# A change to a kernel

A Trainium2 kernel in raw Bass. Each change is traced through the code before it is run; then its result is given, and at the end why.

## The inputs

From the reference program:

~~~python
D_MODEL = 1024
BATCH = 1
SEQ = 512
DEPTH = 1
D_MIX = D_MODEL
HGRN_HEADS = 4
HGRN_HEAD_DIM = 128
D_HGRN = HGRN_HEADS * HGRN_HEAD_DIM
HGRN_CHUNK = 64
TMLP_GROUPS = 4
TMLP_GROUP_DIM = 128
D_TMLP = TMLP_GROUPS * TMLP_GROUP_DIM
TMLP_CHUNK = 128
D_IN = 4 * D_HGRN + 2 * D_TMLP
N_EXPERT_GROUPS = 4
EXPERTS_PER_GROUP = 8
N_EXPERTS = N_EXPERT_GROUPS * EXPERTS_PER_GROUP
TOP_K_IN_GROUP = 2
D_EXPERT = 256
RMS_EPS = 1e-6
LN_EPS = 1e-5
F_FLOOR = 1e-30
kernel_name = "hybrid_hgrn2_tokenmlp_hmoe"
_drawn_inputs = setup_inputs
def setup_inputs(seed: int = 0) -> dict:
    key = jax.random.key(seed)
    ks = jax.random.split(key, 20)
    f32 = jnp.float32
    nrm = lambda k, shape, scale: jax.random.normal(k, shape, f32) * scale
    gain = lambda k, shape: 1.0 + 0.05 * jax.random.normal(k, shape, f32)
    P = TMLP_CHUNK
    return {
        "x": jax.random.normal(ks[0], (BATCH, SEQ, D_MODEL), f32),
        "lb_logits": nrm(ks[1], (DEPTH, D_HGRN), 0.5),
        "norm_mix": gain(ks[2], (DEPTH, D_MODEL)),
        "w_in": nrm(ks[3], (DEPTH, D_MODEL, D_IN), D_MODEL ** -0.5),
        "hgrn_norm": gain(ks[4], (DEPTH, HGRN_HEAD_DIM)),
        "tmlp_ln_g": gain(ks[5], (DEPTH, D_TMLP)),
        "tmlp_ln_b": nrm(ks[6], (DEPTH, D_TMLP), 0.02),
        "w_spatial": nrm(ks[7], (DEPTH, TMLP_GROUPS, P, P), 0.5 * P ** -0.5),
        "b_spatial": 1.0 + nrm(ks[8], (DEPTH, TMLP_GROUPS, P), 0.05),
        "w_out": nrm(ks[9], (DEPTH, D_MIX, D_MODEL), D_MIX ** -0.5),
        "norm_ffn": gain(ks[10], (DEPTH, D_MODEL)),
        "w_router_group": nrm(ks[11], (DEPTH, D_MODEL, N_EXPERT_GROUPS), D_MODEL ** -0.5),
        "w_router_expert": nrm(ks[12], (DEPTH, D_MODEL, N_EXPERTS), D_MODEL ** -0.5),
        "w_gate": nrm(ks[13], (DEPTH, N_EXPERTS, D_MODEL, D_EXPERT), D_MODEL ** -0.5),
        "w_up": nrm(ks[14], (DEPTH, N_EXPERTS, D_MODEL, D_EXPERT), D_MODEL ** -0.5),
        "w_down": nrm(ks[15], (DEPTH, N_EXPERTS, D_EXPERT, D_MODEL), D_EXPERT ** -0.5),
        "norm_final": gain(ks[16], (D_MODEL,)),
    }
def setup_inputs(seed=0):
    import zlib
    import numpy as np
    out = dict(_drawn_inputs(seed))
    spreads = {}
    factors = {'tmlp_ln_g': 2.734, 'tmlp_ln_b': 5.56}
    for name, (base, spread) in spreads.items():
        noise = np.random.default_rng([zlib.crc32(name.encode()), seed]).standard_normal(out[name].shape)
        drawn = base * np.exp(spread * noise) if base else spread * noise
        out[name] = __import__('jax').numpy.asarray(drawn.astype(out[name].dtype))
    for name, factor in factors.items():
        out[name] = (out[name] * factor).astype(out[name].dtype)
    return out
~~~

## The kernel

This version passes the check below. Parts that the changes do not touch are left out, as marked.

~~~python
from contextlib import ExitStack
import concourse.bass as bass
from concourse import mybir
ALU = mybir.AluOpType
ACT = mybir.ActivationFunctionType
AX = mybir.AxisListType.X
F32 = mybir.dt.float32
F32R = mybir.dt.float32r
BF16 = mybir.dt.bfloat16
I32 = mybir.dt.int32
U32 = mybir.dt.uint32
P = 128
RMS_EPS = 1e-6
LN_EPS = 1e-5
F_FLOOR = 1e-30
SLOTS = 64
EMPTY = 4096
LOWEST = -3.0e38
def hybrid_trunk(nc, x, norm_mix, w_in, hgrn_norm, ln_g, ln_b, w_spatial, b_spatial, w_out,
                 norm_ffn, w_rg, w_re, w_gate, w_up, w_down, norm_final, out):
    T, D = x.shape
    NT, KD = T // P, D // P
    G = w_spatial.shape[0]
    C = w_spatial.shape[1]
    NG = w_rg.shape[1]
    NE = w_re.shape[1]
    EPG = NE // NG
    F = w_gate.shape[2]
    KF = F // P
    NL = NG + NE
    HALF = D // 2
    UNIT = 2 * P
    PAIRS = NE // 2
    ROUNDS = T // SLOTS
    LEVELS = C.bit_length() - 1
    assert G * C == HALF and C == P and F == 2 * P and NT == 4 and SLOTS * 2 == P
    assert w_in.shape[1] == 6 * HALF and PAIRS % 2 == 0
    expert_rows = nc.dram_tensor("expert_rows", (2 * T, D), F32, kind="Internal").ap()
    w_in_v = w_in.rearrange("(p k) e -> p k e", k=KD)
    w_out_v = w_out.rearrange("(p k) e -> p k e", k=KD)
    with ExitStack() as ctx:
        def sb(name, shape, dt=F32):
            return ctx.enter_context(nc.sbuf_tensor(name, shape, dt))
        def sem(name):
            return ctx.enter_context(nc.semaphore(name))
        x_sb = sb("x_sb", [P, NT, D])
        arena = sb("arena", [P, KD * T + 4 * KD * HALF + 3 * NT * D + G * T + 2 * HALF])
        arena_at = nc.lookup_mloc(arena).addr
        def at(name, first, shape, dt=F32):
            return nc.alloc_sbuf_tensor_at(name, shape, dt, offset=arena_at + 4 * first)
# ... lines 51 to 69 left out
        out_sb = at("out_sb", R3, [P, NT, D])
# ... lines 71 to 77 left out
        hT = a_hT[:, :].rearrange("p (k t) -> p k t", k=KD)
# ... lines 79 to 88 left out
        THIRD = 2
# ... lines 90 to 95 left out
        er = [er_sb[:, t] for t in range(NT)]
        ident = sb("ident", [P, P])
# ... lines 98 to 109 left out
        wr = sb("wr", [P, KD, NL])
        stat_x, stat_2, stat_f = (sb(n, [P, NT, 4]) for n in ("stat_x", "stat_2", "stat_f"))
# ... lines 112 to 122 left out
        rt_used = [0, G * T]
        def rt(half, *shape):
            n = 1
            for d in shape:
                n *= d
            v = rt_flat[:, rt_used[half]:rt_used[half] + n]
            rt_used[half] += n
            assert rt_used[half] <= (half + 1) * G * T
            if len(shape) == 2:
                return v.rearrange("p (a b) -> p a b", a=shape[0])
            if len(shape) == 3:
                return v.rearrange("p (a b c) -> p a b c", a=shape[0], b=shape[1])
            return v
        logits = rt(0, NT, NL)
        g_max = rt(0, NT, 1)
        g_pick = rt(0, NT, NG)
        g_hot = rt(0, NT, NG)
        e_log = rt(0, NT, NE)
        top8 = rt(0, NT, 8)
        idx8 = rt(0, NT, 8)
        rank_all = rt(0, NT, 2, NE)
        past = rt(0, NT * 2, ROUNDS - 1)
        round_of = rt(0, NT * 2)
        top_i = rt(1, NT, 2)
        g_exp = rt(1, NT, NG)
        g_sum = rt(1, NT)
        gap = rt(1, NT)
        egap = rt(1, NT)
        den = rt(1, NT)
        hot = rt(1, NT, 2, NE)
# ... lines 153 to 158 left out
        gain_fin = gain_ffn[:, :]
# ... lines 160 to 167 left out
        bank = ctx.enter_context(nc.psum_tensor("bank", [P, 8, HALF], F32))
# ... lines 169 to 216 left out
        x2_ms = sem("x2_ms")
        x2_sd = sem("x2_sd")
        h2_ready = sem("h2_ready")
        part_ready = [sem(f"h2_part{n}_ready") for n in range(3)]
        rest_ready = sem("h2_rest_ready")
        logit_done = sem("logits_done")
        r_dve = sem("router_dve")
        r_act = sem("router_act")
        rank_ops = sem("rank_ops")
        rank_done = sem("rank_done")
        steps_ready = sem("steps_ready")
        deal_ready = sem("deal_ready")
        round_ready = sem("round_ready")
# ... lines 230 to 241 left out
        hgT_d = sem("hgT_dve")
        gu_done = sem("gate_up_done")
        silu_done = sem("silu_done")
        hid_ready = sem("hid_ready")
        hidT_done = sem("hidT_done")
        hidT_ready = sem("hidT_ready")
        down_done = sem("down_done")
        yo_a = sem("yo_act")
        yo_d = sem("yo_dve")
        er_loaded = [sem(f"er_loaded{t}") for t in range(NT)]
        fin_loaded = sem("gain_fin_loaded")
        f_dve = sem("final_dve")
        f_y = sem("final_y")
        f_ss = sem("final_ss")
        f_ms = sem("final_ms")
        f_sd = sem("final_sd")
        f_out = sem("final_out")
        out_stored = sem("out_stored")
        s_dve = sem("dve_step")
        block = ctx.enter_context(nc.Block())
        SMALL = 8
        COL = [1, 0, 5, 2, 3, 4]
        UNITS_IN, UNITS = 12, 16
        NZ = 2 * NT + 8 * NT
        K_AT, UPDATE_AT, HEADS_AT = 33, 35, 37
        O_BANK, MIX_BANK = [7, 3, 4, 5], [0, 1, 2, 6]
        LEVEL_AT = [2 * NT + 1 + 3 * n for n in range(LEVELS + 1)]
        Z_BANKS = 3
        def more_steps(eng):
            return eng.value_load(steps[0:1, 0:1], min_val=0, max_val=(ROUNDS - 1) * PAIRS // 2)
        def double_steps(eng):
            return more_steps(eng) + PAIRS // 2
        def z_count(blk, t):
            return blk * NT + t + 1 if blk < 2 else 2 * NT + (blk - 2) * 2 * NT + NT + t + 1
        def unit_done(u):
            return 2 * (u + 1) if u < 4 else 2 * NT + (u - 3) * NT
        def pair_w(w, q):
            return w[q * 2:q * 2 + 2] if isinstance(q, int) else w[bass.ds(q * 2, 2)]
        def load_gate_up(sp, b, q):
            for g, w in enumerate((w_gate, w_up)):
                sp.dma_start(wgu[b][:, :, g, :],
                             pair_w(w, q).rearrange("e (p k) f -> p e (k f)", k=KD)).then_inc(wgu_loaded[b], 16)
        def load_down(sp, b, q):
            sp.dma_start(wd[b], pair_w(w_down, q).rearrange("e (p k) d -> p e (k d)", k=KF))\
              .then_inc(wd_loaded[b], 16)
        @block.sync
        def _(sp):
            for t in range(NT):
                sp.dma_start(x_sb[:, t, :], x[t * P:(t + 1) * P, :]).then_inc(s_x[t], 16)
            for u in range(UNITS):
                if u < UNITS_IN:
                    c0 = COL[u // 2] * HALF + (u % 2) * UNIT
                    src = w_in_v[:, :, c0:c0 + UNIT]
                else:
                    src = w_out_v[:, :, (u - UNITS_IN) * UNIT:(u - UNITS_IN + 1) * UNIT]
                if u >= 2:
                    sp.wait_ge(w_lo_ready, u - 1)
                sp.dma_start(w_raw[:, u % 2], src).then_inc(raw_loaded[u % 2], 16)
                if u == 3:
                    load_down(sp, 0, 0)
            sp.wait_ge(wo_done, 4 * NT)
            load_gate_up(sp, 0, 0)
            load_gate_up(sp, 1, 1)
            sp.wait_ge(logit_done, NT)
            load_down(sp, 1, 1)
            sp.wait_ge(part_ready[2], NT)
            load_gate_up(sp, THIRD, 2)
            sp.wait_ge(steps_ready, 1)
            n_double = double_steps(sp)
            sp.wait_ge(gu_done, 1)
            load_gate_up(sp, 0, 4)
            sp.wait_ge(down_done, 1)
            load_down(sp, 0, 2)
            sp.wait_ge(gu_done, 2)
            load_gate_up(sp, 1, 3)
            sp.wait_ge(down_done, 2)
            load_down(sp, 1, 3)
            sp.wait_ge(down_done, 3)
            load_down(sp, 0, 4)
            def refill(b, n, pair):
                sp.wait_ge(gu_done, n)
                load_gate_up(sp, b, pair)
                sp.wait_ge(down_done, n)
                load_down(sp, b, pair)
            with sp.Fori(2, n_double - 1) as m:
                refill(1, m * 2, (m % (PAIRS // 2)) * 2 + 1)
                refill(0, m * 2 + 1, ((m + 1) % (PAIRS // 2)) * 2)
            refill(1, n_double * 2 - 2, PAIRS - 1)
            for b in range(2):
                sp.wait_ge(scattered[b], n_double * 16)
            for t in range(NT):
                sp.dma_start(er[t], expert_rows[2 * t * P:2 * (t + 1) * P, :]
                             .rearrange("(p j) d -> p j d", j=2)).then_inc(er_loaded[t], 16)
            for t in range(NT):
                sp.wait_ge(f_out, t + 1)
                sp.dma_start(out[t * P:(t + 1) * P, :], out_sb[:, t, :]).then_inc(out_stored, 16)
            sp.wait_ge(out_stored, 16 * NT)
        @block.gpsimd
        def _(pool):
            made = [0]
            def step(ins):
                made[0] += 1
                ins.then_inc(s_cstep, 1)
                pool.wait_ge(s_cstep, made[0])
            step(pool.memset(ident[:, :], 0.0))
            pool.affine_select(out=ident[:, :], in_=ident[:, :], compare_op=ALU.not_equal, fill=1.0, base=0,
                               pattern=[[-1, P]], channel_multiplier=1).then_inc(s_const, 1)
            pool.wait_ge(w_hi_ready, 1)
# ... lines 350 to 374 left out
            pool.tensor_copy(wr[:, :, 0:NG], wr_g[:, :, :])
            pool.tensor_copy(wr[:, :, NG:NL], wr_e[:, :, :]).then_inc(s_const, 1)
            pool.wait_ge(ln_norm, NT)
            for t in range(NT):
# ... lines 379 to 398 left out
            def scatter(b, step_n, limit):
                pool.wait_ge(yo_a, step_n + 1)
                pool.wait_ge(yo_d, step_n + 1)
                src = tab[:, step_n:step_n + 1] if isinstance(step_n, int) else tab[:, bass.ds(step_n, 1)]
                pool.tensor_copy(cur[:, b:b + 1], src).then_inc(cur_ready, 1)
                pool.wait_ge(cur_ready, step_n + 1)
                pool.indirect_dma_start(
                    expert_rows, bass.IndirectOffsetOnAxis(ap=cur[:, b:b + 1], axis=0), yo[b], None,
                    bounds_check=limit(), oob_is_err=False).then_inc(scattered[b], 16)
            pool.wait_ge(tab_ready, 1)
            scatter(0, 0, lambda: 2 * T - 1)
            with pool.If(extra > 0):
                pool.wait_ge(tab_ready, ROUNDS)
            with pool.Fori(1, n_double) as m:
                scatter(1, m * 2 - 1, lambda: pool.snap(m + (2 * T - 1)))
                scatter(0, m * 2, lambda: pool.snap(m + 2 * T))
            scatter(1, n_double * 2 - 1, lambda: pool.snap(n_double + (2 * T - 1)))
        @block.scalar
        def _(act):
            act.dma_start(gain_mix[:, :], norm_mix.rearrange("(p k) -> p k", k=KD)).then_inc(s_gain, 16)
            loads = [(ws_raw[:, :, :], w_spatial.rearrange("g t s -> t g s")),
                     (bs_raw[:, :], b_spatial),
                     (gnorm[:, :], hgrn_norm.unsqueeze(0).to_broadcast([P, C])),
                     (lng[:, :], ln_g.unsqueeze(0).to_broadcast([P, HALF])),
# ... lines 423 to 427 left out
            for t in range(NT):
                act.wait_ge(s_x[t], 16)
                act.activation(junk[:, t, :], x_sb[:, t, :], ACT.Square, accum_out=stat_x[:, t, 0:1]).then_inc(x_ss, 1)
            act.wait_ge(x_ms, 1)
            act.activation(stat_x[:, :, 2], stat_x[:, :, 1], ACT.Sqrt).then_inc(x_sd, 1)
            for dst, src in loads:
                act.dma_start(dst, src).then_inc(s_small, 16)
            def split_high(u):
                act.wait_ge(raw_loaded[u % 2], 16 * (u // 2 + 1))
                if u >= UNITS_IN + 2:
                    act.wait_ge(wo_done, NT * (u - UNITS_IN - 1))
                elif u >= 2:
                    act.wait_ge(z_done, unit_done(u - 2))
                act.activation(w_hi[:, u % 2], w_raw[:, u % 2], ACT.Copy).then_inc(w_hi_ready, 1)
            split_high(0)
            act.wait_ge(s_gain, 16)
# ... lines 444 to 448 left out
            act.activation(wsT[:, :, :].rearrange("p g t -> p (g t)"), bank[:, 5, :], ACT.Copy)
            act.activation(bsT[:, :], bank[:, 6, 0:G], ACT.Copy).then_inc(wsT_ready, 1)
            def k_by_token():
                for h in range(G):
                    act.wait_ge(kt_done, h + 1)
                    act.activation(k_tok[:, h].rearrange("p c k -> p (c k)"), bank[:, 5 + h % 2, :], ACT.Copy)\
                       .then_inc(kt_ready, 1)
            def head_norms():
                for h in range(G):
                    act.wait_ge(o_done, h + 1)
                    if h >= 2:
                        act.wait_ge(o_ms, h - 1)
                    act.activation(squares[:, h % 2, :], bank[:, O_BANK[h], :], ACT.Square).then_inc(o_sq, 1)
                act.wait_ge(o_ms, G + 1)
                act.activation(o_r[:, :, :], o_ss[:, :, :], ACT.Sqrt).then_inc(o_sd, 1)
            split_high(1)
            for u in range(UNITS_IN):
# ... lines 466 to 468 left out
                if blk == 4 and u % 2 == 0:
                    act.wait_ge(bn_done, 1)
                    act.activation(ln_r[:, :], bn2[:, :, 1], ACT.Sqrt).then_inc(ln_sd, 1)
                for n in range(2 if blk < 2 else NT):
                    j = unit_done(u - 1) + n
# ... lines 474 to 477 left out
                    else:
# ... lines 479 to 481 left out
                        act.activation(dst, bank[:, j % Z_BANKS, 0:UNIT],
                                       (ACT.Gelu, ACT.Copy, ACT.Silu, ACT.Gelu)[blk - 2]).then_inc(z_out, 1)
                    if j == K_AT:
                        k_by_token()
# ... lines 486 to 488 left out
            for t in range(NT):
                act.wait_ge(yT_done, t + 1)
                act.activation(hi_T[:, :, t * P:(t + 1) * P],
                               bank[:, 2 * (t % 2):2 * (t % 2) + 2, :].rearrange("p a (k t) -> p (a k) t", t=P),
                               ACT.Copy).then_inc(yT_hi, 1)
            split_high(UNITS_IN + 2)
            split_high(UNITS_IN + 3)
            def mean_square(t):
                act.wait_ge(x2_ready, 3 * NT + t + 1)
                act.activation(junk[:, t, :], x_sb[:, t, :], ACT.Square, accum_out=stat_2[:, t, 0:1]).then_inc(x2_ss, 1)
                act.wait_ge(x2_ms, t + 1)
                act.activation(stat_2[:, t, 2:3], stat_2[:, t, 1:2], ACT.Sqrt).then_inc(x2_sd, 1)
            def h2T_out(t):
                act.wait_ge(h2T_done, t + 1)
                act.activation(hT[:, 0:4, t * P:(t + 1) * P],
                               bank[:, 2 * (t % 2), :].rearrange("p (k t) -> p k t", k=4), ACT.Copy).then_inc(h2T_a, 1)
            def part(n, t):
                act.wait_ge(rest_ready if n else h2_ready, t + 1)
                act.activation(h2_part[n][:, t, :], h2[:, t, :], ACT.Copy).then_inc(part_ready[n], 1)
            mean_square(0)
            for t in range(1, NT):
                mean_square(t)
                h2T_out(t - 1)
                part(0, t - 1)
            h2T_out(NT - 1)
            part(0, NT - 1)
            act.wait_ge(h2_ready, NT)
            act.dma_start(gain_fin, norm_final.unsqueeze(0).to_broadcast([P, D])).then_inc(fin_loaded, 16)
            for t in range(NT):
                part(1, t)
            act.wait_ge(r_dve, 1)
            act.activation(g_exp, g_exp, ACT.Exp).then_inc(r_act, 1)
            act.wait_ge(r_dve, 2)
            act.activation(egap, gap, ACT.Exp).then_inc(r_act, 1)
            act.wait_ge(steps_ready, 1)
            n_double = double_steps(act)
            def gathered_T(n):
                act.wait_ge(hgT_done, n)
                act.activation(hgT[:, 0:4, :], bank[:, 3, :].rearrange("p (k s) -> p k s", k=4), ACT.Copy)\
                   .then_inc(hgT_a, 1)
            def silu(n):
                act.wait_ge(gu_done, n)
                act.activation(silu_g, bank[:, 0, 0:F], ACT.Silu).then_inc(silu_done, 1)
            def hidden_T(n):
                act.wait_ge(hidT_done, n)
                act.activation(hidT, bank[:, 5, 0:F].rearrange("p (k s) -> p k s", k=KF), ACT.Copy)\
                   .then_inc(hidT_ready, 1)
            def rows_out(b, n, uses):
                act.wait_ge(down_done, n)
                if uses is not None:
                    act.wait_ge(scattered[b], uses)
                act.activation(yo[b][:, 0:HALF], bank[:, 1, :], ACT.Copy).then_inc(yo_a, 1)
            gathered_T(1)
            silu(1)
# ... lines 543 to 552 left out
            with act.Fori(1, n_double - 1) as i:
                for b in (1, 0):
                    o = 1 if b else 2
                    silu(i * 2 + (o + 1))
                    rows_out(1 - b, i * 2 + o, i * 16)
                    gathered_T(i * 2 + (o + 2))
                    hidden_T(i * 2 + (o + 1))
            silu(n_double * 2)
            rows_out(0, n_double * 2 - 1, n_double * 16 - 16)
            hidden_T(n_double * 2)
            rows_out(1, n_double * 2, n_double * 16 - 16)
            for t in range(NT):
                act.wait_ge(f_y, t + 1)
                act.activation(junk_last[:, t, :], x_sb[:, t, :], ACT.Square, accum_out=stat_f[:, t, 0:1])\
                   .then_inc(f_ss, 1)
                act.wait_ge(f_ms, t + 1)
                act.activation(stat_f[:, t, 2:3], stat_f[:, t, 1:2], ACT.Sqrt).then_inc(f_sd, 1)
        @block.vector
        def _(dve):
            n_link = [0]
            def link(ins):
                n_link[0] += 1
                ins.then_inc(s_dve, 1)
                dve.wait_ge(s_dve, n_link[0])
            dve.memset(tab[:, :], EMPTY)
            dve.wait_ge(x_ss, NT)
            dve.tensor_scalar(stat_x[:, :, 1], stat_x[:, :, 0], 1.0 / D, RMS_EPS, ALU.mult, ALU.add).then_inc(x_ms, 1)
            dve.wait_ge(x_sd, 1)
            link(dve.reciprocal(stat_x[:, :, 3], stat_x[:, :, 2]))
            for t in range(NT):
                dve.tensor_scalar(y_sb[:, t, :], x_sb[:, t, :], stat_x[:, t, 3:4], None, ALU.mult)\
                   .then_inc(xn_ready, 1)
            def split_low(u):
                dve.wait_ge(w_hi_ready, u + 1)
                dve.tensor_tensor(w_lo[:, u % 2], w_raw[:, u % 2], w_hi[:, u % 2].bitcast(F32), ALU.subtract)\
                   .then_inc(w_lo_ready, 1)
# ... lines 589 to 600 left out
            def merge(n, h):
                j = 1 << (n - 1)
                f = fT[:, h, :].rearrange("p (b two j) -> p b two j", two=2, j=j)
                dve.wait_ge(decayed, n * G + h + 1)
                dve.tensor_tensor(f[:, :, 1, j - 1], f[:, :, 1, j - 1], f[:, :, 0, j - 1],
                                  ALU.mult).then_inc(f_merged, 1)
# ... lines 607 to 702 left out
            for g in range(G):
                dve.wait_ge(mixed_done, g + 1)
                u = y_sb[:, :, HALF + g * C:HALF + (g + 1) * C]
                dve.scalar_tensor_tensor(out=u, in0=bank[:, MIX_BANK[g], :].rearrange("p (n c) -> p n c", n=NT),
                                         scalar=bsT[:, g:g + 1], in1=u, op0=ALU.add, op1=ALU.mult)\
                   .then_inc(y_ready, 1)
            def residual(u, t):
                v = NT * u + t
                cols = x_sb[:, t, u * UNIT:(u + 1) * UNIT]
                dve.wait_ge(wo_done, v + 1)
                dve.tensor_tensor(cols, cols, bank[:, 5 + v % 3, 0:UNIT], ALU.add).then_inc(x2_ready, 1)
            for t in range(NT):
# ... lines 715 to 717 left out
                dve.tensor_tensor(lo_T[:, :, t * P:(t + 1) * P],
                                  bank[:, 2 * (t % 2):2 * (t % 2) + 2, :].rearrange("p a (k t) -> p (a k) t", t=P),
                                  hi_T[:, :, t * P:(t + 1) * P].bitcast(F32), ALU.subtract).then_inc(yT_lo, 1)
            for u in range(UNITS - UNITS_IN):
                if u >= 1 and u < 3:
                    split_low(UNITS_IN + 1 + u)
                for t in range(NT if u < 3 else 0):
                    residual(u, t)
            def norm_2(t):
                dve.wait_ge(x2_ss, t + 1)
                dve.tensor_scalar(stat_2[:, t, 1:2], stat_2[:, t, 0:1], 1.0 / D, RMS_EPS, ALU.mult, ALU.add)\
                   .then_inc(x2_ms, 1)
                dve.wait_ge(x2_sd, t + 1)
                link(dve.reciprocal(stat_2[:, t, 3:4], stat_2[:, t, 2:3]))
                dve.scalar_tensor_tensor(out=h2[:, t, :], in0=x_sb[:, t, :], scalar=stat_2[:, t, 3:4],
                                         in1=gain_ffn[:, :], op0=ALU.mult, op1=ALU.mult).then_inc(h2_ready, 1)
            def h2T_out(t):
                dve.wait_ge(h2T_done, t + 1)
                dve.tensor_copy(hT[:, 4:8, t * P:(t + 1) * P],
                                bank[:, 2 * (t % 2) + 1, :].rearrange("p (k t) -> p k t", k=4)).then_inc(h2T_d, 1)
            for t in range(NT):
                residual(UNITS - UNITS_IN - 1, t)
                norm_2(t)
                if t >= 1:
                    h2T_out(t - 1)
            h2T_out(NT - 1)
            dve.wait_ge(logit_done, NT)
            link(dve.tensor_copy(logits, bank[:, 4, 0:NT * NL].rearrange("p (t e) -> p t e", t=NT)))
            lg, le = logits[:, :, 0:NG], logits[:, :, NG:NL]
            link(dve.reduce_max(g_max[:, :, 0], lg, axis=AX))
            dve.tensor_tensor(g_exp, lg, g_max.to_broadcast([P, NT, NG]), ALU.subtract).then_inc(r_dve, 1)
            link(dve.tensor_tensor(g_hot, lg, g_max.to_broadcast([P, NT, NG]), ALU.is_equal))
            link(dve.tensor_tensor(g_pick, g_hot, first_w[:, :].unsqueeze(1).to_broadcast([P, NT, NG]), ALU.mult))
            link(dve.reduce_max(g_max[:, :, 0], g_pick, axis=AX))
# ... lines 752 to 786 left out
            def slots_of(c):
                dve.tensor_scalar(round_rank, rank, float(-c * SLOTS), None, ALU.add).then_inc(s_dve, 1)
                n_link[0] += 1
                dve.wait_ge(s_dve, n_link[0])
                dve.tensor_tensor(in_round[:, c % 2, :, :],
                                  iota_s[:, 0:SLOTS].unsqueeze(1).to_broadcast([P, NT * 2, SLOTS]),
                                  round_rank.unsqueeze(2).to_broadcast([P, NT * 2, SLOTS]), ALU.is_equal)\
                   .then_inc(round_ready, 1)
            def later_slots_of(c):
                dve.tensor_scalar(round_rank, rank, float(-c * SLOTS), None, ALU.add).then_inc(later_step, 1)
                dve.wait_ge(later_step, c)
                dve.tensor_tensor(in_round[:, c % 2, :, :],
                                  iota_s[:, 0:SLOTS].unsqueeze(1).to_broadcast([P, NT * 2, SLOTS]),
                                  round_rank.unsqueeze(2).to_broadcast([P, NT * 2, SLOTS]), ALU.is_equal)\
                   .then_inc(round_ready, 1)
            def table_of(c):
                dve.wait_ge(slots_done, c + 1)
                dve.tensor_scalar(tab[:, c * PAIRS:(c + 1) * PAIRS], bank[:, 6 + c % 2, 0:PAIRS],
                                  float(EMPTY), None, ALU.add).then_inc(tab_ready, 1)
            def place_tokens(n):
                dve.tensor_tensor(fills[:, :, :], iota_s[:, :].unsqueeze(1).to_broadcast([P, NT * 2, P]),
                                  slot_no[:, :].unsqueeze(2).to_broadcast([P, NT * 2, P]), ALU.is_equal)\
                   .then_inc(fills_ready, 1)
                dve.wait_ge(fills_ready, n)
            def merge_choices(b, n):
                by_choice = fills[:, :, :].rearrange("p (t j) s -> p t j s", j=2)
                dve.tensor_tensor(slot_of[:, b], by_choice[:, :, 0, :], by_choice[:, :, 1, :], ALU.add)\
                   .then_inc(slot_of_ready, 1)
                dve.tensor_scalar(slot_no[:, :], slot_no[:, :], float(-P), None, ALU.add).then_inc(slot_no_moved, 1)
                dve.wait_ge(slot_of_ready, n)
                dve.wait_ge(slot_no_moved, n)
            def slots_filled(b, n):
                place_tokens(n)
                merge_choices(b, n)
            def gathered_T(n):
                dve.wait_ge(hgT_done, n)
                dve.tensor_copy(hgT[:, 4:8, :], bank[:, 4, :].rearrange("p (k s) -> p k s", k=4)).then_inc(hgT_d, 1)
# ... lines 824 to 854 left out
            def hidden(n):
                dve.wait_ge(silu_done, n)
                dve.tensor_tensor(hid, silu_g, bank[:, 0, F:2 * F], ALU.mult).then_inc(hid_ready, 1)
            def rows_out(b, n, uses):
                dve.wait_ge(down_done, n)
                if uses is not None:
                    dve.wait_ge(scattered[b], uses)
                dve.tensor_copy(yo[b][:, HALF:D], bank[:, 2, :]).then_inc(yo_d, 1)
# ... lines 863 to 873 left out
            with dve.Fori(1, n_double - 1) as i:
                for b in (1, 0):
                    o = 1 if b else 2
                    hidden(i * 2 + (o + 1))
                    rows_out(1 - b, i * 2 + o, i * 16)
                    gathered_T(i * 2 + (o + 2))
                    slots_filled(1 - b, i * 2 + (o + 4))
            hidden(n_double * 2)
            rows_out(0, n_double * 2 - 1, n_double * 16 - 16)
            rows_out(1, n_double * 2, n_double * 16 - 16)
            def combine(t):
                dve.wait_ge(er_loaded[t], 16)
                link(dve.scalar_tensor_tensor(out=x_sb[:, t, :], in0=er[t][:, 0, :], scalar=w_top[:, 0, t:t + 1],
                                              in1=x_sb[:, t, :], op0=ALU.mult, op1=ALU.add))
                dve.scalar_tensor_tensor(out=x_sb[:, t, :], in0=er[t][:, 1, :], scalar=w_top[:, 1, t:t + 1],
                                         in1=x_sb[:, t, :], op0=ALU.mult, op1=ALU.add).then_inc(f_y, 1)
            def last_norm(t):
                dve.wait_ge(f_ss, t + 1)
                dve.tensor_scalar(stat_f[:, t, 1:2], stat_f[:, t, 0:1], 1.0 / D, RMS_EPS, ALU.mult, ALU.add)\
                   .then_inc(f_ms, 1)
                dve.wait_ge(f_sd, t + 1)
                link(dve.reciprocal(stat_f[:, t, 3:4], stat_f[:, t, 2:3]))
                dve.scalar_tensor_tensor(out=out_sb[:, t, :], in0=x_sb[:, t, :], scalar=stat_f[:, t, 3:4],
                                         in1=gain_fin, op0=ALU.mult, op1=ALU.mult).then_inc(f_out, 1)
            dve.wait_ge(fin_loaded, 16)
            combine(0)
            for t in range(1, NT):
                combine(t)
                last_norm(t - 1)
            last_norm(NT - 1)
        @block.tensor
        def _(pe):
            def transposes(dst, src_of, n, done):
                for a in range(n):
                    last = pe.transpose(dst(a), src_of(a), ident[:, :])
                last.then_inc(done, 1)
            pe.wait_ge(s_const, 1)
# ... lines 911 to 915 left out
            for g in range(G):
                pe.transpose(bank[:, 5, g * C:(g + 1) * C], ws_raw[:, g, :], ident[:, :])
            pe.transpose(bank[:, 6, 0:G], bs_raw[:, :], ident[0:G, 0:G]).then_inc(wsT_done, 1)
            def scores(n):
                for h in range(G):
# ... lines 921 to 941 left out
            def product(dst, left, right):
                parts = [(0, 0), (0, 1), (1, 0)]
                for k in range(KD):
                    for n, (a, b) in enumerate(parts):
                        last = pe.matmul(dst, left[a](k), right[b](k), start=(k == 0 and n == 0),
                                         stop=(k == KD - 1 and n == 2))
                return last
            def tokens(t):
                return [lambda k: hi_T[:, k, t * P:(t + 1) * P], lambda k: lo_T[:, k, t * P:(t + 1) * P]]
            def unit(u):
                return [lambda k: w_hi[:, u % 2, k, :], lambda k: w_lo[:, u % 2, k, :]]
            def k_by_token():
                for h in range(G):
                    pe.wait_ge(decayed, LEVELS * G + h + 1)
                    if h < 2:
                        pe.wait_ge(attn_kept, (LEVELS + 1) * G)
                    else:
                        pe.wait_ge(kt_ready, h - 1)
                    transposes(lambda c: bank[:, 5 + h % 2, c * C:(c + 1) * C],
                               lambda c: kT[:, h, c * C:(c + 1) * C], NT, kt_done)
            def updates():
                pe.wait_ge(kt_ready, G)
                for h in range(G):
                    if h >= 2:
                        pe.wait_ge(state_ready, h - 1)
                    for c in range(NT - 1):
                        last = pe.matmul(bank[:, 5 + h % 2, c * C:(c + 1) * C], k_tok[:, h, c, :],
                                         i_tok[:, c, h * C:(h + 1) * C], start=True, stop=True)
                    last.then_inc(upd_done, 1)
            def heads():
                for h in range(G):
                    pe.wait_ge(state_ready, h + 1)
                    for c in range(NT):
                        cols = bank[:, O_BANK[h], c * C:(c + 1) * C]
                        last = pe.matmul(cols, attn[:, h, c, :], i_tok[:, c, h * C:(h + 1) * C],
                                         start=True, stop=(c == 0))
                        if c:
                            last = pe.matmul(cols, qT[:, h, c * C:(c + 1) * C], states[:, h, c - 1, :],
                                             start=False, stop=True)
                    last.then_inc(o_done, 1)
# ... lines 982 to 1009 left out
            def width_first(src, t, read_a, read_b, done):
                if t >= 2:
                    pe.wait_ge(read_a, t - 1)
                    pe.wait_ge(read_b, t - 1)
                transposes(lambda k: bank[:, 2 * (t % 2) + k // 4, (k % 4) * P:(k % 4 + 1) * P],
                           lambda k: src[:, t, k:D:KD], KD, done)
            def project(u, t):
                v = NT * u + t
                if v >= 3:
                    pe.wait_ge(x2_ready, v - 2)
                pe.wait_ge(yT_lo, t + 1)
                pe.wait_ge(w_lo_ready, UNITS_IN + u + 1)
                product(bank[:, 5 + v % 3, 0:UNIT], tokens(t), unit(u)).then_inc(wo_done, 1)
            def h2_T(t):
                pe.wait_ge(h2_ready, t + 1)
                width_first(h2, t, h2T_a, h2T_d, h2T_done)
            def route(t):
                pe.wait_ge(h2T_a, t + 1)
                pe.wait_ge(h2T_d, t + 1)
                for k in range(KD):
                    last = pe.matmul(bank[:, 4, t * NL:(t + 1) * NL], hT[:, k, t * P:(t + 1) * P], wr[:, k, :],
                                     start=(k == 0), stop=(k == KD - 1))
                last.then_inc(logit_done, 1)
            pe.wait_ge(y_ready, G)
            width_first(y_sb, 0, yT_hi, yT_lo, yT_done)
            width_first(y_sb, 1, yT_hi, yT_lo, yT_done)
            project(0, 0)
            width_first(y_sb, 2, yT_hi, yT_lo, yT_done)
            project(0, 1)
            width_first(y_sb, 3, yT_hi, yT_lo, yT_done)
            project(0, 2)
            project(0, 3)
            for u in range(1, UNITS - UNITS_IN):
                for t in range(NT):
                    project(u, t)
            h2_T(0)
            h2_T(1)
            route(0)
            h2_T(2)
            route(1)
            h2_T(3)
            route(2)
            route(3)
            pe.wait_ge(rank_ops, 1)
            for t in range(NT + 1):
                cols = bank[:, 5, t * NE:(t + 1) * NE]
                for s in range(min(t + 1, NT)):
                    last = pe.matmul(cols, before_b[:, :] if s == t else ones_b[:, :], hot_b[:, s, :],
                                     start=(s == 0), stop=(s == min(t, NT - 1)))
            last.then_inc(rank_done, 1)
            def slot_rows(c):
                pe.wait_ge(round_ready, c + 1)
                if c >= 2:
                    pe.wait_ge(tab_ready, c - 1)
                for n in range(2 * NT):
                    for parity in range(2):
                        last = pe.matmul(bank[parity * SLOTS:(parity + 1) * SLOTS, 6 + c % 2, 0:PAIRS],
                                         in_round[:, c % 2, n, :], deal[:, n, parity, :],
                                         start=(n == 0), stop=(n == 2 * NT - 1))
                last.then_inc(slots_done, 1)
            def gathered_T(b, n):
                pe.wait_ge(slot_of_ready, n)
                for k in range(KD):
                    for t in range(NT):
                        for p, part in enumerate(h2_part):
                            last = pe.matmul(bank[:, 3 + k // 4, (k % 4) * P:(k % 4 + 1) * P], part[:, t, k:D:KD],
                                             slot_of[:, b, t, :], start=(t == 0 and p == 0),
                                             stop=(t == NT - 1 and p == 2))
                last.then_inc(hgT_done, 1)
            def gate_up(b, n, uses):
                pe.wait_ge(hgT_a, n)
                pe.wait_ge(hgT_d, n)
                pe.wait_ge(wgu_loaded[b], uses * 2)
                for k in range(KD):
                    for e in range(2):
                        w = wgu[b][:, e].rearrange("p g (k f) -> p g k f", k=KD)
                        last = pe.matmul(
                            bank[e * SLOTS:(e + 1) * SLOTS, 0, :].rearrange("p (g f) -> p g f", g=2),
                            hgT[:, k, e * SLOTS:(e + 1) * SLOTS], w[:, :, k, :],
                            start=(k == 0), stop=(k == KD - 1))
                last.then_inc(gu_done, 1)
            def hidden_T(n):
                pe.wait_ge(hid_ready, n)
                transposes(lambda k: bank[:, 5, k * P:(k + 1) * P], lambda k: hid[:, k:F:KF], KF, hidT_done)
# ... lines 1094 to 1142 left out
_INS = ["x", "norm_mix", "w_in", "hgrn_norm", "tmlp_ln_g", "tmlp_ln_b", "w_spatial", "b_spatial", "w_out",
        "norm_ffn", "w_router_group", "w_router_expert", "w_gate", "w_up", "w_down", "norm_final"]
def kernel(**inputs):
# ... lines 1146 to 1150 left out
    for name in _INS:
# ... lines 1152 to 1155 left out
        args.append(nc.dram_tensor(name + "_in", a.shape, F32, kind="ExternalInput").ap())
    out = nc.dram_tensor("out", arrays["x_in"].shape, F32, kind="ExternalOutput").ap()
# ... lines 1158 to 1161 left out
~~~

## The check

Each version is built for the chip and then run in the instruction-level simulator with its race detector on. The run must end, and the outputs must be finite and agree with the reference within bounds. A version can fail by a data race, a semaphore race, a deadlock, NaN or inf, wrong values, a read of memory that it has not written, or a refusal by the build. The simulator fills memory that was never written with NaN and refuses most reads of bytes that still belong to an earlier tile.

## Change 1, to the kernel above

~~~diff
--- before.py
+++ after.py
@@ -133,6 +133,7 @@
             if len(shape) == 3:
                 return v.rearrange("p (a b c) -> p a b c", a=shape[0], b=shape[1])
             return v
+        logits_T = rt(0, T)[0:NL, :]
         logits = rt(0, NT, NL)
         g_max = rt(0, NT, 1)
         g_pick = rt(0, NT, NG)
@@ -220,6 +221,8 @@
         part_ready = [sem(f"h2_part{n}_ready") for n in range(3)]
         rest_ready = sem("h2_rest_ready")
         logit_done = sem("logits_done")
+        logits_T_ready = sem("logits_T_ready")
+        logit_back = sem("logits_by_token")
         r_dve = sem("router_dve")
         r_act = sem("router_act")
         rank_ops = sem("rank_ops")
@@ -248,14 +251,17 @@
         down_done = sem("down_done")
         yo_a = sem("yo_act")
         yo_d = sem("yo_dve")
-        er_loaded = [sem(f"er_loaded{t}") for t in range(NT)]
+        er_loaded = [sem(f"er_loaded{n}") for n in range(2 * NT)]
         fin_loaded = sem("gain_fin_loaded")
         f_dve = sem("final_dve")
         f_y = sem("final_y")
         f_ss = sem("final_ss")
         f_ms = sem("final_ms")
         f_sd = sem("final_sd")
+        f_rs = sem("final_rs")
+        f_scaled = sem("final_scaled")
         f_out = sem("final_out")
+        f_last = sem("final_last")
         out_stored = sem("out_stored")
         s_dve = sem("dve_step")
         block = ctx.enter_context(nc.Block())
@@ -310,10 +316,10 @@
             n_double = double_steps(sp)
             sp.wait_ge(gu_done, 1)
             load_gate_up(sp, 0, 4)
+            sp.wait_ge(gu_done, 2)
+            load_gate_up(sp, 1, 3)
             sp.wait_ge(down_done, 1)
             load_down(sp, 0, 2)
-            sp.wait_ge(gu_done, 2)
-            load_gate_up(sp, 1, 3)
             sp.wait_ge(down_done, 2)
             load_down(sp, 1, 3)
             sp.wait_ge(down_done, 3)
@@ -330,10 +336,11 @@
             for b in range(2):
                 sp.wait_ge(scattered[b], n_double * 16)
             for t in range(NT):
-                sp.dma_start(er[t], expert_rows[2 * t * P:2 * (t + 1) * P, :]
-                             .rearrange("(p j) d -> p j d", j=2)).then_inc(er_loaded[t], 16)
-            for t in range(NT):
-                sp.wait_ge(f_out, t + 1)
+                rows = expert_rows[2 * t * P:2 * (t + 1) * P, :].rearrange("(p j) d -> p j d", j=2)
+                for j in range(2):
+                    sp.dma_start(er[t][:, j, :], rows[:, j, :]).then_inc(er_loaded[2 * t + j], 16)
+            for t in range(NT):
+                sp.wait_ge(f_out if t < NT - 1 else f_last, t + 1 if t < NT - 1 else 1)
                 sp.dma_start(out[t * P:(t + 1) * P, :], out_sb[:, t, :]).then_inc(out_stored, 16)
             sp.wait_ge(out_stored, 16 * NT)
         @block.gpsimd
@@ -413,6 +420,10 @@
                 scatter(1, m * 2 - 1, lambda: pool.snap(m + (2 * T - 1)))
                 scatter(0, m * 2, lambda: pool.snap(m + 2 * T))
             scatter(1, n_double * 2 - 1, lambda: pool.snap(n_double + (2 * T - 1)))
+            pool.wait_ge(fin_loaded, 16)
+            for t in range(NT - 1):
+                pool.wait_ge(f_scaled, t + 1)
+                pool.tensor_tensor(out_sb[:, t, :], out_sb[:, t, :], gain_fin, ALU.mult).then_inc(f_out, 1)
         @block.scalar
         def _(act):
             act.dma_start(gain_mix[:, :], norm_mix.rearrange("(p k) -> p k", k=KD)).then_inc(s_gain, 16)
@@ -505,17 +516,32 @@
             def part(n, t):
                 act.wait_ge(rest_ready if n else h2_ready, t + 1)
                 act.activation(h2_part[n][:, t, :], h2[:, t, :], ACT.Copy).then_inc(part_ready[n], 1)
+            def logits_T_out(t):
+                act.wait_ge(logit_done, t + 1)
+                act.activation(logits_T[:, t * P:(t + 1) * P], bank[0:NL, 4, t * P:(t + 1) * P], ACT.Copy)\
+                   .then_inc(logits_T_ready, 1)
+            act.activation(stat_x[:, :, 2], stat_x[:, :, 1], ACT.Sqrt)
             mean_square(0)
-            for t in range(1, NT):
-                mean_square(t)
-                h2T_out(t - 1)
-                part(0, t - 1)
-            h2T_out(NT - 1)
-            part(0, NT - 1)
+            mean_square(1)
+            mean_square(2)
+            h2T_out(0)
+            mean_square(3)
+            h2T_out(1)
+            part(0, 0)
+            h2T_out(2)
+            part(0, 1)
+            h2T_out(3)
+            for t in range(2):
+                logits_T_out(t)
+                part(0, t + 2)
+            part(1, 0)
+            part(1, 1)
+            logits_T_out(2)
+            logits_T_out(3)
             act.wait_ge(h2_ready, NT)
             act.dma_start(gain_fin, norm_final.unsqueeze(0).to_broadcast([P, D])).then_inc(fin_loaded, 16)
-            for t in range(NT):
-                part(1, t)
+            part(1, 2)
+            part(1, 3)
             act.wait_ge(r_dve, 1)
             act.activation(g_exp, g_exp, ACT.Exp).then_inc(r_act, 1)
             act.wait_ge(r_dve, 2)
@@ -561,12 +587,17 @@
             rows_out(0, n_double * 2 - 1, n_double * 16 - 16)
             hidden_T(n_double * 2)
             rows_out(1, n_double * 2, n_double * 16 - 16)
+            def scale(t):
+                act.wait_ge(f_rs, t + 1)
+                act.activation(out_sb[:, t, :], x_sb[:, t, :], ACT.Copy, scale=stat_f[:, t, 3:4]).then_inc(f_scaled, 1)
             for t in range(NT):
                 act.wait_ge(f_y, t + 1)
                 act.activation(junk_last[:, t, :], x_sb[:, t, :], ACT.Square, accum_out=stat_f[:, t, 0:1])\
                    .then_inc(f_ss, 1)
                 act.wait_ge(f_ms, t + 1)
                 act.activation(stat_f[:, t, 2:3], stat_f[:, t, 1:2], ACT.Sqrt).then_inc(f_sd, 1)
+                if t < NT - 1:
+                    scale(t)
         @block.vector
         def _(dve):
             n_link = [0]
@@ -723,10 +754,11 @@
                     split_low(UNITS_IN + 1 + u)
                 for t in range(NT if u < 3 else 0):
                     residual(u, t)
-            def norm_2(t):
+            def norm_sum(t):
                 dve.wait_ge(x2_ss, t + 1)
                 dve.tensor_scalar(stat_2[:, t, 1:2], stat_2[:, t, 0:1], 1.0 / D, RMS_EPS, ALU.mult, ALU.add)\
                    .then_inc(x2_ms, 1)
+            def norm_scale(t):
                 dve.wait_ge(x2_sd, t + 1)
                 link(dve.reciprocal(stat_2[:, t, 3:4], stat_2[:, t, 2:3]))
                 dve.scalar_tensor_tensor(out=h2[:, t, :], in0=x_sb[:, t, :], scalar=stat_2[:, t, 3:4],
@@ -735,14 +767,24 @@
                 dve.wait_ge(h2T_done, t + 1)
                 dve.tensor_copy(hT[:, 4:8, t * P:(t + 1) * P],
                                 bank[:, 2 * (t % 2) + 1, :].rearrange("p (k t) -> p k t", k=4)).then_inc(h2T_d, 1)
-            for t in range(NT):
-                residual(UNITS - UNITS_IN - 1, t)
-                norm_2(t)
-                if t >= 1:
-                    h2T_out(t - 1)
-            h2T_out(NT - 1)
-            dve.wait_ge(logit_done, NT)
-            link(dve.tensor_copy(logits, bank[:, 4, 0:NT * NL].rearrange("p (t e) -> p t e", t=NT)))
+            LAST = UNITS - UNITS_IN - 1
+            residual(LAST, 0)
+            norm_sum(0)
+            norm_scale(0)
+            residual(LAST, 1)
+            norm_sum(1)
+            residual(LAST, 2)
+            norm_scale(1)
+            norm_sum(2)
+            residual(LAST, 3)
+            norm_scale(2)
+            h2T_out(0)
+            norm_sum(3)
+            norm_scale(3)
+            for t in range(1, NT):
+                h2T_out(t)
+            dve.wait_ge(logit_back, NT)
+            link(dve.tensor_copy(logits, bank[:, 7, 0:NT * NL].rearrange("p (t e) -> p t e", t=NT)))
             lg, le = logits[:, :, 0:NG], logits[:, :, NG:NL]
             link(dve.reduce_max(g_max[:, :, 0], lg, axis=AX))
             dve.tensor_tensor(g_exp, lg, g_max.to_broadcast([P, NT, NG]), ALU.subtract).then_inc(r_dve, 1)
@@ -882,9 +924,10 @@
             rows_out(0, n_double * 2 - 1, n_double * 16 - 16)
             rows_out(1, n_double * 2, n_double * 16 - 16)
             def combine(t):
-                dve.wait_ge(er_loaded[t], 16)
+                dve.wait_ge(er_loaded[2 * t], 16)
                 link(dve.scalar_tensor_tensor(out=x_sb[:, t, :], in0=er[t][:, 0, :], scalar=w_top[:, 0, t:t + 1],
                                               in1=x_sb[:, t, :], op0=ALU.mult, op1=ALU.add))
+                dve.wait_ge(er_loaded[2 * t + 1], 16)
                 dve.scalar_tensor_tensor(out=x_sb[:, t, :], in0=er[t][:, 1, :], scalar=w_top[:, 1, t:t + 1],
                                          in1=x_sb[:, t, :], op0=ALU.mult, op1=ALU.add).then_inc(f_y, 1)
             def last_norm(t):
@@ -892,9 +935,12 @@
                 dve.tensor_scalar(stat_f[:, t, 1:2], stat_f[:, t, 0:1], 1.0 / D, RMS_EPS, ALU.mult, ALU.add)\
                    .then_inc(f_ms, 1)
                 dve.wait_ge(f_sd, t + 1)
+                if t < NT - 1:
+                    dve.reciprocal(stat_f[:, t, 3:4], stat_f[:, t, 2:3]).then_inc(f_rs, 1)
+                    return
                 link(dve.reciprocal(stat_f[:, t, 3:4], stat_f[:, t, 2:3]))
                 dve.scalar_tensor_tensor(out=out_sb[:, t, :], in0=x_sb[:, t, :], scalar=stat_f[:, t, 3:4],
-                                         in1=gain_fin, op0=ALU.mult, op1=ALU.mult).then_inc(f_out, 1)
+                                         in1=gain_fin, op0=ALU.mult, op1=ALU.mult).then_inc(f_last, 1)
             dve.wait_ge(fin_loaded, 16)
             combine(0)
             for t in range(1, NT):
@@ -1027,9 +1073,13 @@
                 pe.wait_ge(h2T_a, t + 1)
                 pe.wait_ge(h2T_d, t + 1)
                 for k in range(KD):
-                    last = pe.matmul(bank[:, 4, t * NL:(t + 1) * NL], hT[:, k, t * P:(t + 1) * P], wr[:, k, :],
+                    last = pe.matmul(bank[0:NL, 4, t * P:(t + 1) * P], wr[:, k, :], hT[:, k, t * P:(t + 1) * P],
                                      start=(k == 0), stop=(k == KD - 1))
                 last.then_inc(logit_done, 1)
+            def logits_by_token(t):
+                pe.wait_ge(logits_T_ready, t + 1)
+                pe.transpose(bank[:, 7, t * NL:(t + 1) * NL], logits_T[:, t * P:(t + 1) * P], ident[0:NL, 0:NL])\
+                  .then_inc(logit_back, 1)
             pe.wait_ge(y_ready, G)
             width_first(y_sb, 0, yT_hi, yT_lo, yT_done)
             width_first(y_sb, 1, yT_hi, yT_lo, yT_done)
@@ -1050,6 +1100,8 @@
             h2_T(3)
             route(2)
             route(3)
+            for t in range(NT):
+                logits_by_token(t)
             pe.wait_ge(rank_ops, 1)
             for t in range(NT + 1):
                 cols = bank[:, 5, t * NE:(t + 1) * NE]
~~~

### Trace

1. Hunks in order.
- `logits_T = rt(0, T)[0:NL, :]`: 512 new columns in router half 0, 36 partitions (NG 4 + NE 32).
- New semaphores `logits_T_ready`, `logit_back`, `f_rs`, `f_scaled`, `f_last`; `er_loaded` grows to 8.
- SP: `load_gate_up(sp, 1, 3)` moves ahead of `load_down(sp, 0, 2)`.
- SP: `er` loaded by 8 DMAs; the last store waits on `f_last`.
- Pool: multiplies `out_sb[:, 0..2]` by `gain_fin`, increments `f_out`.
- ACT: `logits_T_out` reads bank 4; an extra Sqrt on `stat_x`; mean_square, h2T_out and part are reordered; `scale(t)` writes `out_sb`.
- DVE: `norm_2` split in two and reordered; `logits` read from bank 7; `combine` waits twice; `last_norm` increments `f_rs` or `f_last`.
- PE: `route` swaps operands, writes `bank[0:NL, 4, t*P:(t+1)*P]`; `logits_by_token` transposes into bank 7.

2. Space. Half 0 holds G*T = 2048 columns. The old use is 144+4+16+16+128+32+32+256+56+8 = 692, and the new use is 1204, so the assert holds unless the left-out lines 153 to 158 add much. Semaphores grow by 9.

3. Operands. `route`: stationary `wr[:, k, :]` is [128, 36], moving `hT` is [128, 128], output is [36, 128] fp32 inside one bank. The transpose takes [36, 128] to [128, 36] with `ident[0:NL, 0:NL]`, and 144 columns fit bank 7. Pool's `tensor_tensor` touches SBUF only. ACT's `scale=stat_f[:, t, 3:4]` is a [128,1] pointer operand, which the scalar engine takes.

4. Do the groups in bank 4 destroy each other? `route(t)` has `start=(k == 0)`, which clears the written-bits of the bank on quadrants 0 and 1, not the data. The four groups run one after another in matmul program order and each ends before the next begins, so the columns of earlier groups keep their values.

5. Deadlock in the reordered norm phase?
- DVE `residual(3,0)` brings `x2_ready` to 13; ACT `mean_square(0)` waits for 13, gives `x2_ss` 1; DVE `norm_sum(0)`; ACT Sqrt; DVE `norm_scale(0)` gives `h2_ready` 1.
- `residual(3,1)` gives 14, `mean_square(1)`, `norm_sum(1)`, `residual(3,2)` gives 15, `norm_scale(1)`, `mean_square(2)`, `norm_sum(2)`, `residual(3,3)` gives 16, `norm_scale(2)`.
- PE `project(3,3)` is v = 15 and waits `x2_ready >= 13`, which is met.
- `h2_T(0)` needs `h2_ready` 1, so both `h2T_out(0)` run. `mean_square(3)` needs 16, then `norm_sum(3)` follows DVE's `h2T_out(0)`.
- `h2_T(2)` needs `h2T_a`, `h2T_d` >= 1; `h2_T(3)` needs them >= 2; `route(3)` needs 4. ACT's `h2T_out(3)` needs `h2T_done` 4, which PE gives before `route(2)`.
This part runs to its end.

6. Is the ACT read of bank 4 kept apart from PE's writes to bank 4? ACT order after `h2T_out(3)`: `logits_T_out(0)`, `part(0,2)`, `logits_T_out(1)`, `part(0,3)`.
- `logits_T_out(0)` waits only `act.wait_ge(logit_done, 1)`, then reads `bank[0:36, 4, 0:128]`. `logit_done` is 1 after `route(0)`, long before.
- PE `route(2)` writes `bank[0:36, 4, 256:384]` after waits on `h2T_a >= 3`, `h2T_d >= 3`. `route(3)` writes columns 384:512 after `h2T_a >= 4`, `h2T_d >= 4`.
- `h2T_a` reaches 4 on completion of ACT's `h2T_out(3)`, the instruction right before `logits_T_out(0)`. So `route(3)` is released as ACT begins its read of bank 4.
- `route` has no wait on `logits_T_ready`; only `logits_by_token` has one, and it comes after `route(3)`.
- `logits_T_out(1)` waits for `logit_done` 2 and has the same gap to `route(2)` and `route(3)`; `logits_T_out(2)` waits for 3 and is unordered with `route(3)`.
The columns are disjoint, but the partitions 0..35 are quadrants 0 and 1 for both sides. The Trainium skill, PSUM — Partial Sum Buffer, states that two engines on one bank and quadrant collide even at different addresses, and that the guard is per bank and quadrant. The old code had that guard: `dve.wait_ge(logit_done, NT)` before the single read. The new reads lose it: an unordered ACT read against a PE write in bank 4, present in the semaphore graph on every schedule.

7. ACT then reaches `part(1, 0)` before `logits_T_out(2)`. Is there a cycle? `part(1, 0)` waits `rest_ready >= 1`. The line that increments `rest_ready` is left out (not in the printed DVE or Pool code). If DVE made it after `dve.wait_ge(logit_back, NT)`, there would be a cycle: `logit_back` 4 needs `logits_T_ready` 4, which needs ACT past `part(1, 1)`. If Pool makes it, none arises. The printed lines do not decide this, and it lies later than step 6 in ACT's stream.

8. The extra `act.activation(stat_x[:, :, 2], stat_x[:, :, 1], ACT.Sqrt)`. It reads a column written before `x_ms`, on which ACT waited. It overwrites a column that DVE's `reciprocal` read at the start. That read is linked before `xn_ready`, and ACT has since waited on `yT_done`, far downstream through PE. The write is ordered, and no later printed line reads the column.

9. Bank 7. Its last earlier reader is `residual` with 5 + v % 3 = 7, v = 14, done at `x2_ready` 15. ACT waited for 16 in `mean_square(3)` before incrementing `logits_T_ready`, on which PE waits. DVE reads it after `logit_back >= 4`, past all four transposes. That bank is closed.

10. `logits_T` is written per tile by ACT and read by PE after `logits_T_ready >= t+1`. The earlier occupant of `rt_flat` is defined in left-out lines, so ACT's first write there cannot be checked.

11. SP reorder. `load_gate_up(sp, 1, 3)` still follows `gu_done >= 2`, and `load_down(sp, 0, 2)` still follows `down_done >= 1`. Whether `gu_done` 2 can arrive without that second `wd[0]` load depends on the left-out PE loop; gate_up waits on `wgu_loaded` only.

12. Tail. For t = 0: ACT Square after `f_y` 1, DVE `f_ms`, ACT Sqrt, DVE `reciprocal` increments `f_rs`, ACT `scale(0)` writes `out_sb[:, 0]`, Pool waits `f_scaled` 1 and `fin_loaded`, SP waits `f_out` 1. DVE runs `combine(1)` before `last_norm(0)` and needs nothing from ACT for it. Tile 3 goes by `f_last`, one incrementer. Each `er` half has its own semaphore at 16. Whether `out_sb` aliases `er_sb` is left out.

13. Weighing. The norm phase, bank 7 and the tail close on printed waits. The possible cycle at `part(1, 0)` rests on an unseen line and comes later. The first fault on printed lines is `logits_T_out(0)` reading bank 4 with nothing ordering it against `route(2)` and `route(3)`. The forecast is a PSUM bank conflict, with the remaining doubt being a detector that compares bytes rather than banks.

Verdict before the run: it fails with a data race (chance of passing: 14 in 100).

### Result

The version failed with a data race.

~~~text
PsumBankConflict: PSUM bank conflict (core 0): Activation READ(bank) and the earlier PE WRITE(bank) both use PSUM bank 4, partitions 0-31, and nothing orders them: the earlier instruction is PE instruction #1657 and engine Activation is only synchronized with PE instructions through #1649.
Prior Instruction I-3462 :  PE Matmult out=[dt.float32@bank_set+2304:[[4096, 36], [1, 128]]] in=[dt.float32@a_hT_50_set+3840:[[4096, 128], [1, 128]], dt.float32@wr_set+252:[[288, 128], [1, 36]]] start_tensor_calc=False stop_tensor_calc=True tile_size=(128, 64) tile_position=(0, 0)  update:S[logits_done]++1
Current Instruction I-638 : ACT Activation wait:S[logits_done]>=1 out=[dt.float32@a_fk_set:[[4096, 36], [1, 128]]] in=[dt.float32@bank_set+2048:[[4096, 36], [1, 128]], 0, 1, 0] func=ActivationFunctionType.Copy  update:S[logits_T_ready]++1
~~~

## Trying a fix

Step 6 found it: I-638 is `logits_T_out(0)`, released by `logits_done` >= 1. The bank 4 write, PE #1657 at column 256, is the last matmul of `route(2)`. The shared wait needs `NT`, covering all four reads.

~~~diff
--- before.py
+++ after.py
@@ -518,5 +518,5 @@
                 act.activation(h2_part[n][:, t, :], h2[:, t, :], ACT.Copy).then_inc(part_ready[n], 1)
             def logits_T_out(t):
-                act.wait_ge(logit_done, t + 1)
+                act.wait_ge(logit_done, NT)
                 act.activation(logits_T[:, t * P:(t + 1) * P], bank[0:NL, 4, t * P:(t + 1) * P], ACT.Copy)\
                    .then_inc(logits_T_ready, 1)
~~~

All four ACT reads now follow `route(3)`, whose needs, `h2T_a` and `h2T_d` at 4, do not depend on those reads. PE then transposes into bank 7 and next touches bank 4 after the router. No cycle arises on printed lines. The likely Pool source of `rest_ready`, left-out arena aliases and the rewritten tail remain as doubts; they could hide a second fault, but most orders follow the old ones. Chance of passing: 80 in 100.

The patched version passed the check.

The run confirms that the shared wait closes the conflict and that no second fault shows; the patched version was not run on a chip. The patch cures the fault: no `route` is left to write bank 4 during the four reads. It gives up the overlap of ACT's copies of tiles 0 to 2, and of the `part` copies queued behind `logits_T_out(0)`, with later routes. Separate banks per tile, chosen in `route` and `logits_T_out`, would be another place to mend, if each such bank is free by then.

## Why change 1 failed

The rule is the one that step 6 takes from the Trainium skill, PSUM — Partial Sum Buffer: accesses of two engines to one bank and quadrant need an order even where their columns are disjoint. Before the change, `dve.wait_ge(logit_done, NT)` put the single read of bank 4 after every `route`.

By that page a chip is harmed too: an overlap raises `PSUM_COLLISION` (status 1004) and colliding reads mostly return wrong data. `route(3)`, whose last ACT condition is met by the `h2T_out(3)` just before this read, can overlap it, and so can `route(2)`, which the message names (not run).

The trace in hindsight. Step 6 decided it and holds. Step 11 is false in one clause: `gate_up` waits on `hgT_a` and `hgT_d` as well as `wgu_loaded`; this has no bearing on the failure. The result settles step 13's doubt: for accesses of two engines to PSUM the detector compares bank and quadrant, not bytes. The patched version leaves the `part(1, 0)` line of step 7 in its place and ran to its end, so no cycle forms there in that simulator run; the assert of step 2 held, since the failing version was built. Steps 2, 7, 10, 11 and 12 rested partly on left-out lines.

To carry over. When a change moves a PSUM read from after the last matmul group to per tile, check that no later group writes the same bank and quadrant unordered with that read; disjoint columns do not separate them, while a different bank or quadrant, a wait on the reader's semaphore, or a read held until the last group is done does.
